# A change to a kernel

A Trainium2 kernel in raw Bass. Each change is traced through the code before it is run; then its result is given, and at the end why.

## The inputs

From the reference program:

~~~python
D_MODEL = 2048
BATCH = 1
SEQ = 256
DEPTH = 1
DEC_BATCH = 8
DEC_SEQ = 1
PAST_LEN = 2048
PAGE_SIZE = 128
RET_HEADS = 8
RET_DK = 128
RET_DV = 256
RET_QK = RET_HEADS * RET_DK
RET_V = RET_HEADS * RET_DV
RET_CHUNK = 128
ROPE_BASE = 10000.0
HG_HEADS = 8
HG_DK = 128
HG_DV = 128
HG_K = HG_HEADS * HG_DK
HG_V = HG_HEADS * HG_DV
HG_CHUNK = 16
D_FF = -(-8 * D_MODEL // (3 * 256)) * 256
EPS = 1e-6
IN_SIZES = [RET_QK, RET_QK, RET_V, RET_V, HG_K, HG_K, HG_V, HG_V, D_MODEL, D_MODEL]
IN_TOTAL = int(sum(IN_SIZES))
IN_OFFSETS = [int(o) for o in np.cumsum(IN_SIZES)[:-1]]
kernel_name = 'hybrid_retnet_hgrn2_step'
_drawn_inputs = setup_inputs
def setup_inputs(seed: int = 0) -> dict:
    key = jax.random.key(seed)
    ks = jax.random.split(key, 16)
    f32 = jnp.float32
    nrm = lambda k, shape, s: (jax.random.normal(k, shape, f32) * s)
    return {
        'x_prompt': nrm(ks[0], (BATCH, SEQ, D_MODEL), 1.0),
        'x_sample': nrm(ks[1], (DEC_BATCH, DEC_SEQ, D_MODEL), 1.0),
        'state_ret': nrm(ks[2], (DEPTH, DEC_BATCH, RET_HEADS, RET_DK, RET_DV), 0.5),
        'state_hgrn': nrm(ks[3], (DEPTH, DEC_BATCH, HG_HEADS, HG_DK, HG_DV), 0.5),
        'w_in': nrm(ks[4], (DEPTH, D_MODEL, IN_TOTAL), D_MODEL ** -0.5),
        'w_ret_out': nrm(ks[5], (DEPTH, RET_V, D_MODEL), RET_V ** -0.5),
        'w_hgrn_out': nrm(ks[6], (DEPTH, HG_V, D_MODEL), HG_V ** -0.5),
        'w_out': nrm(ks[7], (DEPTH, D_MODEL, D_MODEL), D_MODEL ** -0.5),
        'norm_mix': 1.0 + nrm(ks[8], (DEPTH, D_MODEL), 0.02),
        'norm_ffn': 1.0 + nrm(ks[9], (DEPTH, D_MODEL), 0.02),
        'hgrn_norm': 1.0 + nrm(ks[10], (DEPTH, HG_DV), 0.02),
        'hgrn_lb_logits': nrm(ks[11], (DEPTH + 1, HG_K), 0.5),
        'w_ffn_in': nrm(ks[12], (DEPTH, D_MODEL, 2 * D_FF), D_MODEL ** -0.5),
        'w_ffn_out': nrm(ks[13], (DEPTH, D_FF, D_MODEL), D_FF ** -0.5),
        'norm_final': 1.0 + nrm(ks[14], (D_MODEL,), 0.02),
    }
def setup_inputs(seed=0):
    import zlib
    import numpy as np
    out = dict(_drawn_inputs(seed))
    spreads = {}
    factors = {'norm_ffn': 4.061, 'hgrn_norm': 7.63, 'norm_final': 2.783}
    for name, (base, spread) in spreads.items():
        noise = np.random.default_rng([zlib.crc32(name.encode()), seed]).standard_normal(out[name].shape)
        drawn = base * np.exp(spread * noise) if base else spread * noise
        out[name] = __import__('jax').numpy.asarray(drawn.astype(out[name].dtype))
    for name, factor in factors.items():
        out[name] = (out[name] * factor).astype(out[name].dtype)
    return out
~~~

## The kernel

This version passes the check below. Parts that the changes do not touch are left out, as marked.

~~~python
from contextlib import ExitStack
import concourse.bass as bass
from concourse import mybir
ALU = mybir.AluOpType
ACT = mybir.ActivationFunctionType
F32 = mybir.dt.float32
F32R = mybir.dt.float32r
I32 = mybir.dt.int32
AX = mybir.AxisListType
P = 128
D = 2048
KT = D // P
NP = 256
NS = 8
T = NP + NS
H = 8
DK = 128
RV = 256
HV = 128
FF = 5632
FT = FF // P
EPS = 1e-6
NLEV = 7
RQ, RK, RVO, RG = 0, 1024, 2048, 4096
HQ, HF, HI, HG = 6144, 7168, 8192, 9216
GA, GB = 10240, 12288
RING = 4
CK = 4
WARM = 12
SLOT = 264
LINE = 256
HEAD_CHUNKS, MERGE_CHUNKS, PAIR_CHUNKS, IN_CHUNKS, OUT_CHUNKS = 20, 14, 4, 8, 11
C_MERGE = H * HEAD_CHUNKS
C_WOUT = C_MERGE + 8 * MERGE_CHUNKS
C_FIN = C_WOUT + 8 * PAIR_CHUNKS
C_FOUT = C_FIN + (FT // 2) * IN_CHUNKS
C_END = C_FOUT + 8 * OUT_CHUNKS
A_MERGE, B_MERGE = 3 * H, 2 * H
A_WOUT, B_WOUT = A_MERGE + 8, B_MERGE + 8
A_FIN, B_FIN = A_WOUT + 4, B_WOUT + 4
A_FOUT, B_FOUT = A_FIN + FT // 2, B_FIN + FT // 2
# ... lines 42 to 44 left out
K_ROPE = 0
K_MASK = K_ROPE + 4 * T
K_CARRY = K_MASK + H * P
K_LEVEL = K_CARRY + H * P
K_IDENT = K_LEVEL + NLEV * P
K_KDEC = K_IDENT + 2 * P
K_GAMMA = K_KDEC + 2 * H
K_SIZE = K_GAMMA + H
K_PIECES = (K_MASK, K_MASK + 3 * NP, K_MASK + 6 * NP, K_SIZE)
H_PHASE, RO_PHASE, HO_PHASE, M_PHASE, H2_PHASE, HID_PHASE = 192, 192, 192, 192, 192, 32
DVE_STORES = [(0, 2), (2, 2), (4, 2), (6, 2), (8, 1), (9, 1)]
POOL_STORES = [(10, 1), (11, 2), (13, 2), (15, 1)]
RES0 = 19
V_MIX, V_FFN, V_FINAL, V_HG, V_LB = 0, KT, 2 * KT, 3 * KT, 3 * KT + 1
V_SIZE = V_LB + 2 * H
def halves(ap, s):
    v = ap.rearrange("p (b two s) -> p b two s", two=2, s=s)
    return v[:, :, 0, :], v[:, :, 1, :]
def build(nc, consts, vectors, xT, w_in, w_ret, w_hg, w_out, w_fin, w_fout, s_ret, s_hg,
          yT, ret_p, hg_p, ret_s, hg_s):
    with ExitStack() as ctx:
        def sem(name):
            return ctx.enter_context(nc.semaphore(name))
        def alloc(stack, name, shape, dt=F32):
            return stack.enter_context(nc.sbuf_tensor(name, shape, dt))
        def at_phase(stack, name, shape, phase, dt=F32):
            gap = (phase - -(-nc.sbuf_base // 32) * 32) % LINE
            if gap:
                alloc(stack, f"{name}_gap", [P, gap // 4])
            return alloc(stack, name, shape, dt)
        def ring(name, dt=F32):
            slots = at_phase(ctx, name, [P, RING, CK, SLOT], 0, dt)
            return [slots[:, s, :, 0:256] for s in range(RING)]
        raw, hi, lo = ring("raw"), ring("hi", F32R), ring("lo", F32R)
        ones = alloc(ctx, "ones", [P, P])
        head_mean = alloc(ctx, "head_mean", [P, 2, 64])
        vec = alloc(ctx, "vec", [P, V_SIZE])
        rms_inv = alloc(ctx, "rms_inv", [P, T])
        epsilon = alloc(ctx, "epsilon", [P, 1])
        table_load = alloc(ctx, "table_load", [P, 2])
        early = ExitStack()
        h_hi = at_phase(early, "h_hi", [P, KT, T], H_PHASE, F32R)
        h_lo = at_phase(early, "h_lo", [P, KT, T], H_PHASE, F32R)
        ret_o = alloc(early, "ret_o", [P, 2 * H, T])
        hg_o = alloc(early, "hg_o", [P, H, T])
        heads = ExitStack()
        cst = alloc(heads, "cst", [P, K_SIZE])
        lb = alloc(heads, "lb", [P, H])
        omlb = alloc(heads, "omlb", [P, H])
        lb_tmp = alloc(heads, "lb_tmp", [P, 4, H])
        q_only = alloc(heads, "q_only", [P, 2, NS * 16 + 1])
        hq_only = alloc(heads, "hq_only", [P, 2, NS * 16 + 1])
        norm_tmp = ExitStack()
        x_in = alloc(norm_tmp, "x_in", [P, KT, T])
        x_sq = alloc(norm_tmp, "x_sq", [P, KT, T])
        norm_tmp.close()
        forget = alloc(heads, "forget", [P, T])
        hkey = alloc(heads, "hkey", [P, T])
        hkey_back = alloc(heads, "hkey_back", [P, P])
        hval_back = alloc(heads, "hval_back", [P, P])
        hquery = alloc(heads, "hquery", [P, T])
        hig = alloc(heads, "hig", [P, 2, T])
# ... lines 107 to 155 left out
        ro_hi = at_phase(merge, "ro_hi", [P, 2 * H, T], RO_PHASE, F32R)
        ro_lo = at_phase(merge, "ro_lo", [P, 2 * H, T], RO_PHASE, F32R)
        ho_hi = at_phase(merge, "ho_hi", [P, H, T], HO_PHASE, F32R)
        ho_lo = at_phase(merge, "ho_lo", [P, H, T], HO_PHASE, F32R)
        m_hi = at_phase(merge, "m_hi", [P, KT, T], M_PHASE, F32R)
        m_lo = at_phase(merge, "m_lo", [P, KT, T], M_PHASE, F32R)
        merge.close()
        early.close()
        late = ExitStack()
        x2 = alloc(late, "x2", [P, KT, T])
        sq = alloc(late, "sq", [P, 2, T])
        sq_sum = alloc(late, "sq_sum", [P, 2, T])
        gate_sig = alloc(late, "gate_sig", [P, 2, T])
        gate = alloc(late, "gate", [P, 2, T])
        gate_up = alloc(late, "gate_up", [P, 2, T])
        h2_f = alloc(late, "h2_f", [P, 2, T])
        h2_hi = at_phase(late, "h2_hi", [P, KT, T], H2_PHASE, F32R)
        h2_lo = at_phase(late, "h2_lo", [P, KT, T], H2_PHASE, F32R)
        hid_hi = at_phase(late, "hid_hi", [P, FT, T], HID_PHASE, F32R)
        hid_lo = at_phase(late, "hid_lo", [P, FT, T], HID_PHASE, F32R)
        late.close()
        c_rope = cst[:, K_ROPE:K_ROPE + 4 * T].rearrange("p (a c t) -> p a c t", a=2, c=2)
        c_ident = cst[:, K_IDENT:K_IDENT + P]
        c_level = cst[:, K_LEVEL:K_LEVEL + NLEV * P].bitcast(I32).rearrange("p (l b j) -> p l b j", l=NLEV, b=2)
        c_diag = cst[:, K_IDENT:K_IDENT + 2 * P].rearrange("p (b n) -> p b n", b=2)
        c_kdec = cst[:, K_KDEC:K_KDEC + 2 * H].rearrange("p (b h) -> p b h", b=2)
        def psum(name, banks):
            return ctx.enter_context(nc.psum_tensor(name, [P, banks, 512], F32))
        pA = psum("pA", 2)
        pB = psum("pB", 2)
        p4 = psum("p4", 1)
        p56 = psum("p56", 2)
        p7 = psum("p7", 1)
        pC = [p56[:, 0, 0:T], p56[:, 1, 0:T]]
        pD = [p4[:, 0, 0:T], p7[:, 0, 0:T]]
        pair_a = [pA[:, 0, 0:T], pA[:, 1, 0:T]]
        pair_b = [pB[:, 0, 0:T], pB[:, 1, 0:T]]
        raw_full = [sem(f"raw_full{i}") for i in range(RING)]
        raw_half = [sem(f"raw_half{i}") for i in range(RING)]
        hi_done = sem("hi_done")
        split_done = sem("split_done")
        chunk_used = sem("chunk_used")
        a_free, b_free = sem("a_free"), sem("b_free")
# ... lines 199 to 205 left out
        sumsq_done = sem("sumsq_done")
        std_done = sem("std_done")
        inv_done = sem("inv_done")
# ... lines 209 to 228 left out
        sample_outputs = sem("sample_outputs")
        outputs_squared = sem("outputs_squared")
        squares_summed = sem("squares_summed")
        o_root_inverted, o_inv_done = sem("o_root_inverted"), sem("o_inv_done")
        normed = sem("normed")
        state_in_ret, state_in_hg = sem("state_in_ret"), sem("state_in_hg")
        state_out = sem("state_out")
        prompt_out_ret, prompt_out_hg = sem("prompt_out_ret"), sem("prompt_out_hg")
        o_hi_done, o_split = sem("o_hi_done"), sem("o_split")
        ga_done, gb_done = sem("ga_done"), sem("gb_done")
        m_step = sem("m_step")
        m_hi_done, m_done = sem("m_hi_done"), sem("m_done")
        c_free, d_free = sem("c_free"), sem("d_free")
        x_again = sem("x_again")
        res_step = sem("res_step")
        h2_scaled, h2_hi_done, h2_done = sem("h2_scaled"), sem("h2_hi_done"), sem("h2_done")
        gate_sig_done = sem("gate_sig_done")
        gate_step = sem("gate_step")
        hid_hi_done, hid_done = sem("hid_hi_done"), sem("hid_done")
        y_gain = sem("y_gain")
        y_scaled, y_out = sem("y_scaled"), sem("y_out")
        inv_copied, y_scaled_by_pool = sem("inv_copied"), sem("y_scaled_by_pool")
        first_tile = sem("first_tile")
        ret_mid_full, ret_mid_done = sem("ret_mid_full"), sem("ret_mid_done")
        hg_mid_full, hg_mid_done = sem("hg_mid_full"), sem("hg_mid_done")
        hg_end_full, hg_end_done = sem("hg_end_full"), sem("hg_end_done")
        carried = sem("carried")
        x_first, first_raw = sem("x_first"), [sem(f"first_raw{i}") for i in range(3)]
        v_dram = nc.dram_tensor("v_rows", [H, NS, RV], F32, kind="Internal").ap()
        hv_dram = nc.dram_tensor("hv_rows", [H, NS, HV], F32, kind="Internal").ap()
        def rows(w):
            return w.rearrange("(c k p) n -> c p k n", k=CK, p=P)
        v_in, v_ret, v_hg, v_out = rows(w_in), rows(w_ret), rows(w_hg), rows(w_out)
        v_fin, v_fout = rows(w_fin), rows(w_fout)
        def half(i, first, col, t):
            return v_in[i][:, :, first + 1024 * t:][:, :, bass.ds(col, 128)]
        def stage_of(i, first):
            if first and 13 <= i <= 17:
                return (None, 13, 14, 15, 16)[i - 13]
            return i
        block = ctx.enter_context(nc.Block())
        @block.sync
        def _(sp):
            sp.sem_inc(prompt_out_ret, 16)
            sp.sem_inc(prompt_out_hg, 16)
            sp.sem_inc(state_out, 32)
            def load_x(i):
                sp.dma_start(x_in[:, 4 * i:4 * i + 4, :], xT[:, 4 * i:4 * i + 4, :]).then_inc(x_in_full[i], 16)
            def load(k, c, src):
                sp.wait_ge(split_done, c + 1)
                sp.dma_start(raw[k % RING], src).then_inc(raw_full[k % RING], 16)
            def load_halves(k, c, first, col, i=None):
                s, i = k % RING, k % 4 if i is None else i
                sp.wait_ge(split_done, c + 1)
                sp.dma_start(raw[s][:, :, 0:128], half(i, first, col, 0)).then_inc(raw_full[s], 16)
                sp.dma_start(raw[s][:, :, 128:256], half(i, first, col, 1)).then_inc(raw_half[s], 16)
            def columns(k, c, view, n, col, first=0):
                for i in range(n):
                    load(k + i, c + i, view[i][:, :, first:][:, :, bass.ds(col, 256)])
            def load_ret_states(h, part):
                if part == 0:
                    sp.wait_ge(state_out, h * 32 + 32)
                two = slice(2 * part, 2 * part + 2)
                sp.dma_start(S_ret[:, two, :], s_ret[two, bass.ds(h, 1), :, :].rearrange("b h d e -> d (b h) e")
                             ).then_inc(state_in_ret, 16)
            def load_hg_states(h, part):
                two = slice(2 * part, 2 * part + 2)
                sp.dma_start(S_hg[:, two, :], s_hg[two, bass.ds(h, 1), :, :].rearrange("b h d e -> d (b h) e")
                             ).then_inc(state_in_hg, 16)
            def load_consts(first, last, done):
                sp.dma_start(cst[:, first:last], consts[:, first:last]).then_inc(done, 16)
# ... lines 300 to 347 left out
            with sp.Fori(0, 4) as it:
                for u in range(2):
                    columns(4 * u, it * 8 + (C_WOUT + 4 * u), v_out, 4, it * 512, 256 * u)
                    if u == 0:
                        sp.wait_ge(chunk_used, C_WOUT + RING)
                        sp.dma_start(x2[:, bass.ds(it * 4, 4), :], xT[:, bass.ds(it * 4, 4), :]).then_inc(x_again, 16)
            with sp.Fori(0, FT // 2) as j:
                columns(0, j * 8 + C_FIN, v_fin, 4, j * 256)
# ... lines 356 to 364 left out
        def _(act):
            copy = nc.scalar.copy
            fn = nc.scalar.activation
            def split_hi(k, c, n, halves_in=None):
                for i in range(n):
                    s = (k + i) % RING
                    act.wait_ge(raw_full[s], 16 * ((c + i) // RING + 1) if isinstance(c, int)
                                else (c + i - s) * 4 + 16)
                    if halves_in is not None:
                        act.wait_ge(raw_half[s], halves_in)
                    act.wait_ge(chunk_used, c + (i + 1))
                    copy(hi[s], raw[s]).then_inc(hi_done, 1)
# ... lines 377 to 382 left out
            def square(i):
                fn(x_sq[:, 4 * i:4 * i + 4, :], x_in[:, 4 * i:4 * i + 4, :], ACT.Square).then_inc(x_squared, 1)
            def gained_tile_hi(k):
                return fn(h_hi[:, k, :], x_in[:, k, :], ACT.Copy, scale=vec[:, V_MIX + k:V_MIX + k + 1])
            def gained_hi(i):
                act.wait_ge(x_in_full[i], 16)
                for k in range(4 * i, 4 * i + 4):
                    last = gained_tile_hi(k)
                last.then_inc(h_hi_done, 1)
# ... lines 392 to 409 left out
            def rms_root(n):
                act.wait_ge(sumsq_done, n)
                fn(rms_inv[:], p4[:, 0, 0:T], ACT.Sqrt, bias=epsilon[:], scale=1.0 / D).then_inc(std_done, 1)
            def tail(i, h):
                if i == 0:
                    act.wait_ge(sample_outputs, h * 2)
                    fn(o_sq[:, 0:2, :], oT[:], ACT.Square).then_inc(outputs_squared, 1)
                    fn(o_sq[:, 2, :], ohT[:], ACT.Square).then_inc(outputs_squared, 1)
                elif i == 2:
                    act.wait_ge(p56_full, h * N56 + (SS2 + 1 - N56))
                    fn(o_root[:], p56[:, 0, 0:T], ACT.Sqrt, bias=epsilon[:]).then_inc(p56_free, 1)
            def spread_norms(h):
                act.wait_ge(o_root_inverted, h)
                for n in range(2):
                    for part in (slice(0, 64), slice(64, 128)):
                        copy(o_inv[part, n, :], o_root[64 * n:64 * n + 64, :]).then_inc(o_inv_done, 1)
            def gate_sigmoids(h):
                act.wait_ge(a_free, h * 3 + 2)
                fn(hq_sig[:], hqf[:, 0, :], ACT.Sigmoid).then_inc(hqf_sig, 1)
                fn(z_sig[:], hqf[:, 1, :], ACT.Sigmoid).then_inc(hqf_sig, 1)
                fn(z_nsig[:], hqf[:, 1, :], ACT.Sigmoid, scale=-1.0).then_inc(hqf_sig, 1)
            def head(h, first=False):
                c = h * HEAD_CHUNKS
                for i in range(HEAD_CHUNKS):
# ... lines 434 to 471 left out
                    if i == (12 if first else 9):
                        if first:
                            act.wait_ge(cst_in, 48)
                        act.wait_ge(state_in_ret, h * 64 + 64)
                        fn(S_ret[:], S_ret[:], ACT.Copy, scale=cst[:, bass.ds(h + K_GAMMA, 1)]).then_inc(ret_scaled, 1)
                    elif i == (17 if first else 10):
                        act.wait_ge(state_in_hg, h * 64 + 64)
# ... lines 479 to 483 left out
                    elif i == 7:
                        act.wait_ge(chunk_used, c + (8 + RING))
                        copy(qk_raw[:], pB[:, :, 0:T]).then_inc(qk_copied, 1)
                        copy(qk_swap[0:64], pB[64:128, :, 0:T]).then_inc(qk_copied, 1)
                        copy(qk_swap[64:128], pB[0:64, :, 0:T]).then_inc(b_free, 1)
                    elif step == 15:
                        act.wait_ge(b_free, h * 2 + 3)
                        copy(hval_back[:], hig[:, 0, P:NP][:, ::-1]).then_inc(hval_turned, 1)
                        fn(hg_sig[:], hig[:, 1, :], ACT.Sigmoid).then_inc(hg_sig_done, 1)
                        act.wait_ge(normed, h * 4 + 4)
                        act.wait_ge(p4_full, h * N4 + (OR1 + 1))
                        copy(oT[:, :, 0:NP], p4[:, 0, :].rearrange("p (e n) -> p e n", e=2)).then_inc(p4_free, 1)
                        act.wait_ge(p7_free, h * N7 + (SF1 + 2))
                        act.dma_start(hv_dram[bass.ds(h, 1)].rearrange("h b e -> (h b) e"), hv_row[0:NS]
# ... lines 498 to 500 left out
                    elif step == 16:
                        act.wait_ge(p7_full, h * N7 + (TI2 + 1))
                        copy(hval_nat[:], p7[:, 0, 0:256].rearrange("p (b e) -> p b e", b=2))
                        copy(kbar_nat[:], p7[:, 0, 256:512].rearrange("p (b e) -> p b e", b=2)).then_inc(p7_free, 1)
                        act.wait_ge(hv_row_out, h * 16 + 16)
                        act.dma_start(hv_all[:], hv_dram[bass.ds(h, 1)].broadcast_to([P, NS, HV])).then_inc(hv_all_in, 16)
                    elif step == 14:
                        act.wait_ge(ret_mid_full, h + 1)
                        copy(S_mid[:], pA[:, 0, 0:RV]).then_inc(ret_mid_done, 1)
                        act.wait_ge(v_row_out, h * 16 + 16)
                        act.dma_start(v_all[:], v_dram[bass.ds(h, 1)].broadcast_to([P, NS, RV])).then_inc(v_all_in, 16)
                    elif i == 18:
                        act.wait_ge(hg_mid_full, h + 1)
                        copy(hg_mid[:], pB[:, 0, 0:HV]).then_inc(hg_mid_done, 1)
                    if i == 18:
                        act.wait_ge(ret_updated, h + 1)
                        act.dma_start(ret_s[:, bass.ds(h, 1), :, :].rearrange("b h d e -> d (b h) e"), S_ret[:]
                                      ).then_inc(state_out, 16)
                    elif i == 19:
                        act.wait_ge(a_free, h * 3 + 4)
                        fn(rg_sig[:], rg_gate[:], ACT.Sigmoid).then_inc(rg_sig_done, 1)
                        act.wait_ge(p4_full, h * N4 + (OH3 + 1))
                        copy(ohT[:, 0:NP], p4[:, 0, 0:NP]).then_inc(p4_free, 1)
                        act.wait_ge(hg_end_done, h + 1)
                        act.dma_start(hg_p[bass.ds(h, 1)].rearrange("h d e -> (h d) e"), hg_stage[:]
                                      ).then_inc(prompt_out_hg, 16)
                        act.wait_ge(p7_full, h * N7 + (RD3 + 1))
                        copy(o_rows[:], p7[:, 0, 0:384]).then_inc(p7_free, 1)
                        act.wait_ge(hg_updated, h + 1)
                        act.dma_start(hg_s[:, bass.ds(h, 1), :, :].rearrange("b h d e -> d (b h) e"), S_hg[:]
                                      ).then_inc(state_out, 16)
            head(0, first=True)
            with act.Fori(1, H) as h:
                head(h)
            def merge_two(it, first=False):
                for u in range(2):
                    c = it * (2 * MERGE_CHUNKS) + (C_MERGE + u * MERGE_CHUNKS)
                    for i in range(MERGE_CHUNKS):
                        split_hi(u * MERGE_CHUNKS + 4 + i, c + (4 + i), 1)
                        if first and u == 0:
# ... lines 541 to 548 left out
                            if 4 <= i < 8:
                                k = 4 * (i - 4)
                                copy(ro_hi[:, k:k + 4, :], ret_o[:, k:k + 4, :]).then_inc(o_hi_done, 1)
                            elif 8 <= i < 10:
                                k = 4 * (i - 8)
                                copy(ho_hi[:, k:k + 4, :], hg_o[:, k:k + 4, :]).then_inc(o_hi_done, 1)
                        if i == 3:
                            act.wait_ge(a_free, it * 2 + (A_MERGE + u + 2))
                            fn(ga_sig[:], ga_sig[:], ACT.Sigmoid).then_inc(ga_done, 1)
                        elif i == 7:
                            act.wait_ge(b_free, it * 2 + (B_MERGE + u + 2))
                            fn(gb_sig[:], gb_sig[:], ACT.Sigmoid).then_inc(gb_done, 1)
                    act.wait_ge(m_step, it * 4 + (2 * u + 2))
                    copy(m_hi[:, bass.ds(it * 4 + 2 * u, 2), :], m_a[:]).then_inc(m_hi_done, 1)
            merge_two(0, first=True)
            with act.Fori(1, 4) as it:
                merge_two(it)
            with act.Fori(0, 4) as it:
                for u in range(2):
                    split_hi(4 + 4 * u, it * 8 + (C_WOUT + 4 + 4 * u), 4)
                    act.wait_ge(h2_scaled, it * 2 + (u + 1))
                    copy(h2_hi[:, bass.ds(it * 4 + 2 * u, 2), :], h2_f[:]).then_inc(h2_hi_done, 1)
            def gate_pair(j, first=False):
                split_hi(4, j * 8 + (C_FIN + 4), 4)
                if first:
                    rms_root(2)
                act.wait_ge(a_free, j + (A_FIN + 2))
                fn(gate_sig[:], gate[:], ACT.Sigmoid).then_inc(gate_sig_done, 1)
                split_hi(8, j * 8 + (C_FIN + 8), 4)
                act.wait_ge(gate_step, j * 2 + 2)
                copy(hid_hi[:, bass.ds(j * 2, 2), :], gate_up[:]).then_inc(hid_hi_done, 1)
            gate_pair(0, first=True)
            with act.Fori(1, FT // 2) as j:
                gate_pair(j)
            for c in range(C_FOUT + RING, C_END):
                split_hi(c, c, 1)
            fn(table_load[:, 0:1], epsilon[:], ACT.Sqrt)
            rms_root(3)
            act.wait_ge(inv_done, 3)
            copy(p7[:, 0, 0:T], rms_inv[:]).then_inc(inv_copied, 1)
            for n, (k, size) in enumerate(POOL_STORES):
                act.wait_ge(y_scaled_by_pool, n + 1)
                act.dma_start(yT[:, k:k + size, :], x2[:, k:k + size, :]).then_inc(y_out, 16)
            act.wait_ge(y_out, 16 * (len(DVE_STORES) + len(POOL_STORES)))
        @block.gpsimd
        def _(pool):
            tt = nc.gpsimd.tensor_tensor
            pool.sem_inc(normed, 4)
            nc.gpsimd.memset(q_only[:], 0.0).then_inc(query_rows_clear, 1)
            nc.gpsimd.memset(hq_only[:], 0.0).then_inc(query_rows_clear, 1)
            for n, k in ((1, 4), (2, 8)):
                pool.wait_ge(x_squared, n + 1)
                if n == 2:
                    pool.wait_ge(squares_added, 1)
                tt(x_sq[:, 0:4, :], x_sq[:, 0:4, :], x_sq[:, k:k + 4, :], ALU.add).then_inc(squares_added, 1)
            steps = 2 + 5 * NLEV + 3
            def last_outputs(h):
                pool.wait_ge(o_inv_done, h * 4)
                tt(oT[:], oT[:], o_inv[:, 0:1, :].broadcast_to([P, 2, T]), ALU.mult).then_inc(normed, 1)
                tt(ohT[:], ohT[:], o_inv[:, 1, :], ALU.mult).then_inc(normed, 1)
                pool.wait_ge(normed, h * 4 + 2)
                tt(ret_o[:, bass.ds(h * 2 - 2, 2), :], oT[:], rg_gate[:], ALU.mult).then_inc(normed, 1)
                tt(hg_o[:, bass.ds(h - 1, 1), :].rearrange("p h t -> p (h t)"), ohT[:], hg_gate[:], ALU.mult
                   ).then_inc(normed, 1)
            def levels(h, first=False):
                count = [0]
                def step(ins):
                    count[0] += 1
                    ins.then_inc(products, 1)
                    pool.wait_ge(products, h * steps + count[0])
                pool.wait_ge(forget_done, h * 3 + 3)
                tt(q_lev[0][:].rearrange("p (b s) -> p b s", s=1), halves(hquery[:, 0:NP], 1)[1],
                   halves(forget[:, 0:NP], 1)[1], ALU.mult).then_inc(products, 1)
                nc.gpsimd.tensor_copy(run_f[:], forget[:, 0:NP]).then_inc(products, 1)
                count[0] += 2
                step(nc.gpsimd.memset(run_g[:], 1.0))
# ... lines 625 to 635 left out
                        count[0] += 1
                    tt(kl0, k0[:, 0:n], g0[:, 0:n], ALU.mult).then_inc(products, 1)
                    count[0] += 1
                    step(tt(kl1, k0[:, n:], g0[:, n:], ALU.mult))
                    step(tt(g0, g0, f1[:, :, s - 1:s].broadcast_to(shape), ALU.mult))
                    step(tt(f1, f1, f0[:, :, s - 1:s].broadcast_to(shape), ALU.mult))
                    if i == 1 and not first:
                        last_outputs(h)
                tt(q_lev[NLEV][:], hquery[:, P:NP], run_f[:, P:NP], ALU.mult).then_inc(products, 1)
                tt(kbar[:, 0:P], hkey[:, 0:P], run_g[:, 0:P], ALU.mult).then_inc(products, 1)
                count[0] += 2
                step(tt(kbar[:, P:NP][:, ::-1], hkey[:, P:NP], run_g[:, P:NP], ALU.mult))
                assert count[0] == steps
            levels(0, first=True)
            with pool.Fori(1, H) as h:
                levels(h)
            for g in range(8):
                pool.wait_ge(res_step, RES0 + 2 * g + (1 if g < 7 else 3))
                tt(x2[:, 2 * g:2 * g + 2, :], x2[:, 2 * g:2 * g + 2, :],
                   vec[:, V_FINAL + 2 * g:V_FINAL + 2 * g + 2].rearrange("p (k a) -> p k a", a=1
                   ).broadcast_to([P, 2, T]), ALU.mult).then_inc(y_gain, 1)
            pool.wait_ge(inv_done, 3)
            pool.wait_ge(y_gain, 8)
            for k, size in POOL_STORES:
                tt(x2[:, k:k + size, :], x2[:, k:k + size, :], rms_inv[:].rearrange("p (a t) -> p a t", a=1
                   ).broadcast_to([P, size, T]), ALU.mult).then_inc(y_scaled_by_pool, 1)
        @block.vector
        def _(dve):
            tt, ts = nc.vector.tensor_tensor, nc.vector.tensor_scalar
            stt = nc.vector.scalar_tensor_tensor
            def split_lo(k, c, n):
                for i in range(n):
                    s = (k + i) % RING
                    dve.wait_ge(hi_done, c + (i + 1))
                    tt(lo[s], raw[s], hi[s].bitcast(F32), ALU.subtract).then_inc(split_done, 1)
            dve.sem_inc(split_done, RING)
            nc.vector.memset(epsilon[:], EPS).then_inc(setup_done, 1)
            nc.vector.memset(ones[:], 1.0).then_inc(setup_done, 1)
            nc.vector.memset(head_mean[:, 0, :], 1.0 / RV).then_inc(setup_done, 1)
            nc.vector.memset(head_mean[:, 1, :], 1.0 / HV).then_inc(setup_done, 1)
            dve.wait_ge(vec_in, 16)
            logits = vec[:, V_LB:V_LB + 2 * H].rearrange("p (r h) -> p r h", r=2)
            tt(lb_tmp[:, 0, :], logits[:, 0, :], logits[:, 1, :], ALU.max).then_inc(lb_max, 1)
# ... lines 679 to 681 left out
            def gained_tile_lo(k):
                return stt(h_lo[:, k, :], x_in[:, k, :], vec[:, V_MIX + k:V_MIX + k + 1],
                           h_hi[:, k, :].bitcast(F32), ALU.mult, ALU.subtract)
            def gained_lo(i):
                dve.wait_ge(h_hi_done, 4 + i)
                for k in range(4 * i, 4 * i + 4):
                    last = gained_tile_lo(k)
                last.then_inc(h_done, 1)
# ... lines 690 to 707 left out
            def lower_bounds():
                dve.wait_ge(lb_exp, 1)
                tt(lb_tmp[:, 3, :], lb_tmp[:, 1, :], lb_tmp[:, 2, :], ALU.add).then_inc(lb_step, 1)
                dve.wait_ge(lb_step, 1)
                nc.vector.reciprocal(lb_tmp[:, 0, :], lb_tmp[:, 3, :]).then_inc(lb_step, 1)
                dve.wait_ge(lb_step, 2)
                tt(lb[:], lb_tmp[:, 1, :], lb_tmp[:, 0, :], ALU.mult).then_inc(lb_step, 1)
                dve.wait_ge(lb_step, 3)
                ts(omlb[:], lb[:], -1.0, 1.0, ALU.mult, ALU.add).then_inc(lb_step, 1)
            def add_squares(out, other, n):
                dve.wait_ge(x_squared, n)
                dve.wait_ge(squares_added, n - 2)
                tt(out, out, other, ALU.add).then_inc(squares_added, 1)
            def rms_reciprocal(n):
                dve.wait_ge(std_done, n)
                nc.vector.reciprocal(rms_inv[:], rms_inv[:]).then_inc(inv_done, 1)
                dve.wait_ge(inv_done, n)
            inv_pair = rms_inv[:].rearrange("p (a t) -> p a t", a=1).broadcast_to([P, 2, T])
            def place_queries(out, q):
                return nc.vector.tensor_copy(
                    out[:, :, 0:128].rearrange("p r (g j) -> p r g j", g=4)[:, :, :, 0],
                    q.rearrange("p (r g) -> p r g", r=2)).then_inc(queries_placed, 1)
            def level_psum(n):
                return p56[:, n // 4, (n % 4) * P:(n % 4) * P + P].rearrange("p (k j) -> p k j", k=2)
            def tail(i, h):
                if i == 0:
                    dve.wait_ge(p4_full, h * N4 + (TO4 + 1 - N4))
                    of_sample = p4[:, 0, 0:384].rearrange("p (e g r) -> p e r g", e=3, g=4)[:, :, 0:2]
                    nc.vector.tensor_copy(oT[:, :, NP:T].rearrange("p e (r g) -> p e r g", r=2), of_sample[:, 0:2]
                                          ).then_inc(sample_outputs, 1)
                    nc.vector.tensor_copy(ohT[:, NP:T].rearrange("p (r g) -> p r g", r=2), of_sample[:, 2]
                                          ).then_inc(sample_outputs, 1)
                    dve.wait_ge(sample_outputs, h * 2)
                    dve.sem_inc(p4_free, 1)
                    dve.wait_ge(outputs_squared, h * 2 - 1)
                    tt(o_sq[:, 0, :], o_sq[:, 0, :], o_sq[:, 1, :], ALU.add).then_inc(squares_summed, 1)
            def invert_norms(h):
                dve.wait_ge(p56_free, h * N56 + (SS2 + 2 - N56))
                nc.vector.reciprocal(o_root[:], o_root[:]).then_inc(o_root_inverted, 1)
            def forget_gates(h):
                dve.wait_ge(hqf_sig, h * 3 + 3)
                ts(forget[:], z_sig[:], omlb[:, bass.ds(h, 1)], lb[:, bass.ds(h, 1)], ALU.mult, ALU.add
                   ).then_inc(forget_done, 1)
                ts(hkey[:], z_nsig[:], omlb[:, bass.ds(h, 1)], None, ALU.mult).then_inc(forget_done, 1)
                dve.wait_ge(a_free, h * 3 + 2)
                tt(hquery[:], hqf[:, 0, :], hq_sig[:], ALU.mult).then_inc(forget_done, 1)
            def gate_parts(h, first=False):
                ts(hkey_back[:], z_nsig[:, P:NP][:, ::-1], omlb[:, bass.ds(h, 1)], None, ALU.mult).then_inc(hkey_turned, 1)
                dve.wait_ge(forget_done, h * 3 + 3)
                if first:
                    dve.wait_ge(query_rows_clear, 2)
                place_queries(hq_only, hquery[:, NP:T])
            def head(h, first=False):
                c = h * HEAD_CHUNKS
                for i in range(HEAD_CHUNKS):
# ... lines 763 to 880 left out
            def merge_two(it, first=False):
                for u in range(2):
                    c = it * (2 * MERGE_CHUNKS) + (C_MERGE + u * MERGE_CHUNKS)
                    for i in range(MERGE_CHUNKS):
# ... lines 885 to 891 left out
                        if first and u == 0:
# ... lines 893 to 895 left out
                            elif i == 3:
                                dve.wait_ge(o_inv_done, 4 * H)
                                tt(oT[:], oT[:], o_inv[:, 0:1, :].broadcast_to([P, 2, T]), ALU.mult).then_inc(normed, 1)
                                tt(ohT[:], ohT[:], o_inv[:, 1, :], ALU.mult).then_inc(normed, 1)
                                dve.wait_ge(normed, H * 4 + 1)
# ... lines 901 to 909 left out
                        if i == 11:
                            dve.wait_ge(chunk_used, c + (12 + RING))
                            dve.wait_ge(ga_done, it * 2 + (u + 1))
                            tt(m_a[:], p56[:, :, 0:T], ga_sig[:], ALU.mult).then_inc(c_free, 1)
                        elif i == 13:
                            dve.wait_ge(chunk_used, c + (14 + RING))
# ... lines 916 to 924 left out
            with dve.Fori(1, 4) as it:
                merge_two(it)
            nc.vector.memset(sq_sum[:], 0.0).then_inc(res_step, 1)
            def squares(x_pair, base):
                tt(sq[:], x_pair, x_pair, ALU.mult).then_inc(res_step, 1)
                dve.wait_ge(res_step, base + 1)
                tt(sq_sum[:], sq_sum[:], sq[:], ALU.add).then_inc(res_step, 1)
            with dve.Fori(0, 4) as it:
                for u in range(2):
# ... lines 934 to 940 left out
                    tt(h2_f[:], x_pair, vec[:, bass.ds(it * 4 + (V_FFN + 2 * u), 2)].rearrange("p (k a) -> p k a", a=1
                       ).broadcast_to([P, 2, T]), ALU.mult).then_inc(h2_scaled, 1)
                    dve.wait_ge(res_step, it * 4 + (2 * u + 1))
                    squares(x_pair, it * 4 + (2 * u + 1))
# ... lines 945 to 947 left out
            dve.wait_ge(res_step, 17)
            tt(sq_sum[:, 0, :], sq_sum[:, 0, :], sq_sum[:, 1, :], ALU.add).then_inc(res_step, 1)
            def gate_pair(j, first=False):
                split_lo(4, j * 8 + (C_FIN + 4), 4)
                if first:
                    rms_reciprocal(2)
                    nc.vector.memset(sq_sum[:], 0.0).then_inc(res_step, 1)
                dve.wait_ge(chunk_used, j * 8 + (C_FIN + 4 + RING))
                tt(gate[:], pA[:, :, 0:T], inv_pair, ALU.mult).then_inc(a_free, 1)
# ... lines 957 to 970 left out
            for g in range(8):
# ... lines 972 to 975 left out
                if g == 7:
                    for t in range(2):
                        if t == 0:
                            dve.wait_ge(first_tile, 8)
                        else:
                            dve.wait_ge(chunk_used, C_END + RING)
                        tt(x2[:, 14 + t, :], psum_pair[:, t, 0:T], x2[:, 14 + t, :], ALU.add).then_inc(free, 1)
                        dve.wait_ge(free, used + 5 + t)
                        tt(sq[:, t, :], x2[:, 14 + t, :], x2[:, 14 + t, :], ALU.mult).then_inc(res_step, 1)
                    break
                dve.wait_ge(chunk_used, C_FOUT + (g + 1) * OUT_CHUNKS + RING)
                x_pair = x2[:, 2 * g:2 * g + 2, :]
                tt(x_pair, psum_pair[:, :, 0:T], x_pair, ALU.add).then_inc(free, 1)
                dve.wait_ge(free, used + g // 2 + 2)
                tt(sq[:], x_pair, x_pair, ALU.mult).then_inc(res_step, 1)
                dve.wait_ge(res_step, RES0 + 2 * g + 1)
                tt(sq_sum[:], sq_sum[:], sq[:], ALU.add).then_inc(res_step, 1)
                if g == 6:
                    dve.wait_ge(res_step, RES0 + 14)
                    tt(sq_sum[:, 0, :], sq_sum[:, 0, :], sq_sum[:, 1, :], ALU.add).then_inc(res_step, 1)
            dve.wait_ge(std_done, 3)
            nc.vector.reciprocal(rms_inv[:], rms_inv[:]).then_inc(inv_done, 1)
            dve.wait_ge(inv_done, 3)
            dve.wait_ge(y_gain, 8)
            for n, (k, size) in enumerate(DVE_STORES):
                factor = rms_inv[:].rearrange("p (a t) -> p a t", a=1) if n == 0 else p7[:, :, 0:T]
                if n == 1:
                    dve.wait_ge(inv_copied, 1)
                tt(x2[:, k:k + size, :], x2[:, k:k + size, :], factor.broadcast_to([P, size, T]), ALU.mult
                   ).then_inc(y_scaled, 1)
        @block.tensor
        def _(pe):
            mm, transpose = nc.tensor.matmul, nc.tensor.transpose
            def use_chunk(k, c, i, n, outs, a_hi, a_lo, in_turn=False):
                s = k % RING
                pe.wait_ge(split_done, c + (RING + 1))
                for q in range(2 * CK):
                    t, j = (q // CK, q % CK) if in_turn else (q % 2, q // 2)
                    kt = CK * i + j
                    w_hi, w_lo = hi[s][:, j, t * P:t * P + P], lo[s][:, j, t * P:t * P + P]
                    mm(outs[t][:, ::-1], w_hi, a_hi[:, kt, ::-1], start=(kt == 0), stop=False)
                    mm(outs[t][:, ::-1], w_hi, a_lo[:, kt, ::-1], start=False, stop=False)
                    last = mm(outs[t][:, ::-1], w_lo, a_hi[:, kt, ::-1], start=False, stop=(kt == CK * n - 1))
                    if in_turn and q == CK - 1:
                        last.then_inc(first_tile, 1)
                last.then_inc(chunk_used, 1)
            def group(k, c, n, outs, a_hi, a_lo, ready=None, in_turn=False):
                for i in range(n):
                    if ready:
                        pe.wait_ge(ready[0], CK * (i + 1) // ready[1])
                    use_chunk(k + i, c + i, i, n, outs, a_hi, a_lo, in_turn and i == n - 1)
# ... lines 1027 to 1032 left out
            steps = 2 + 5 * NLEV + 3
            def natural(out, src, width, second=None):
                for b in range(2):
                    block = src[:, b * P:b * P + P] if second is None or b == 0 else second
                    last = transpose(out[:, b * width:b * width + 128], block, c_ident)
                return last
            def row_of(out, samples):
                return transpose(out, samples, c_ident)
# ... lines 1041 to 1055 left out
            def attend(i, h):
                if i == 13:
                    pe.wait_ge(p7_free, h * N7 + (TK0 + 1))
                    pe.wait_ge(rotated, h * 3 + 3)
                    natural(p7[:, 0, 0:256], qk[:, 1, :], 128).then_inc(p7_full, 1)
                    pe.wait_ge(p4_free, h * N4 + (SC0 + 1))
                    for b in range(2):
# ... lines 1063 to 1071 left out
                elif i == 14:
                    pe.wait_ge(p7_free, h * N7 + (TK0 + 2))
                    pe.wait_ge(p56_free, h * N56 + (TV0 + 2))
                    pe.wait_ge(a_free, h * 3 + 3)
                    mm(pA[:, 0, 0:RV], kd_nat[:, 0, :], v_nat[:, 0, :], start=True, stop=True).then_inc(ret_mid_full, 1)
                elif i == 15:
                    pe.wait_ge(p4_free, h * N4 + (OR1 + 1))
# ... lines 1079 to 1089 left out
                    pe.wait_ge(b_free, h * 2 + 3)
                    row_of(p7[0:NS, 0, 384:512], hig[:, 0, NP:T]).then_inc(p7_full, 1)
                elif i == 16:
                    pe.wait_ge(products, h * steps + steps)
# ... lines 1094 to 1096 left out
                    natural(p7[:, 0, 0:256], hig[:, 0, :], 128, second=hval_back[:])
                    natural(p7[:, 0, 256:512], kbar, 128).then_inc(p7_full, 1)
                    pe.wait_ge(p4_free, h * N4 + (R2 + 1))
                    for b in range(2):
# ... lines 1101 to 1108 left out
                elif i == 18:
                    pe.wait_ge(p7_free, h * N7 + (TI2 + 2))
                    pe.wait_ge(b_free, h * 2 + 3)
                    mm(pB[:, 0, 0:HV], kbar_nat[:, 0, :], hval_nat[:, 0, :], start=True, stop=True).then_inc(hg_mid_full, 1)
                elif i == 19:
                    pe.wait_ge(p4_free, h * N4 + (OH3 + 1))
# ... lines 1115 to 1147 left out
            def sum_x_squares():
                pe.wait_ge(squares_added, 4)
                for k in range(2):
                    last = mm(p4[:, 0, 0:T], ones[:], x_sq[:, k, :], start=(k == 0), stop=(k == 1))
                last.then_inc(sumsq_done, 1)
            def first_head():
                pe.wait_ge(a_free, 1)
# ... lines 1155 to 1170 left out
            def head(h):
                c = h * HEAD_CHUNKS
                for g, (pair, free, used) in enumerate((
                        (pair_a, a_free, h * 3 + 1), (pair_b, b_free, h * 2 + 1), (pair_a, a_free, h * 3 + 2),
                        (pair_b, b_free, h * 2 + 2), (pair_a, a_free, h * 3 + 3))):
                    pe.wait_ge(free, used)
                    if g == 1:
                        pe.wait_ge(hg_end_done, h)
                    for i in range(4):
                        use_chunk(4 * g + i, c + (4 * g + i), i, 4, pair, h_hi, h_lo)
                        tail(4 * g + i, h)
                        attend(4 * g + i, h)
            first_head()
            with pe.Fori(1, H) as h:
                head(h)
            def merge_two(it, first=False):
                for u in range(2):
                    c = it * (2 * MERGE_CHUNKS) + (C_MERGE + u * MERGE_CHUNKS)
# ... lines 1189 to 1214 left out
                group(0, it * 8 + C_WOUT, 4, pair_a, m_hi, m_lo, ready=(m_done, 2))
                pe.wait_ge(b_free, it + (B_WOUT + 1))
                group(4, it * 8 + (C_WOUT + 4), 4, pair_b, m_hi, m_lo)
            def total_squares():
                mm(p4[:, 0, 0:T], ones[:], sq_sum[:, 0, :], start=True, stop=True).then_inc(sumsq_done, 1)
            def gate_pair(j, first=False):
                pe.wait_ge(a_free, j + (A_FIN + 1))
                group(0, j * 8 + C_FIN, 4, pair_a, h2_hi, h2_lo, ready=(h2_done, 2) if first else None)
                if first:
                    pe.wait_ge(res_step, 1 + 17)
                    total_squares()
                pe.wait_ge(b_free, j + (B_FIN + 1))
                group(4, j * 8 + (C_FIN + 4), 4, pair_b, h2_hi, h2_lo)
            gate_pair(0, first=True)
            with pe.Fori(1, FT // 2) as j:
                gate_pair(j)
            for g in range(8):
                pair, free, used = ((pair_a, a_free, A_FOUT), (pair_b, b_free, B_FOUT))[g % 2]
                pe.wait_ge(free, used + g // 2 + 1)
                group(g * OUT_CHUNKS, C_FOUT + g * OUT_CHUNKS, OUT_CHUNKS, pair, hid_hi, hid_lo,
                      ready=(hid_done, 2) if g == 0 else None, in_turn=True)
            pe.wait_ge(res_step, RES0 + 15)
            mm(p4[:, 0, 0:T], ones[:], sq_sum[:, 0, :], start=True, stop=False)
            pe.wait_ge(res_step, RES0 + 16)
            mm(p4[:, 0, 0:T], ones[:], sq[:, 0, :], start=False, stop=False)
            pe.wait_ge(res_step, RES0 + 17)
            mm(p4[:, 0, 0:T], ones[:], sq[:, 1, :], start=False, stop=True).then_inc(sumsq_done, 1)
def constants(np):
    half = DK // 2
    inv_freq = (np.float32(10000.0) ** (-np.arange(half, dtype=np.float32) / np.float32(half))).astype(np.float32)
    pos = np.concatenate([np.arange(NP), np.full(NS, 2048)]).astype(np.float32)
    ang = (pos[None, :] * inv_freq[:, None]).astype(np.float32).astype(np.float64)
    cos = np.concatenate([np.cos(ang), np.cos(ang)])
    sin = np.concatenate([-np.sin(ang), np.sin(ang)])
    scale = DK ** -0.5
    rope = np.stack([cos, sin, cos * scale, sin * scale], axis=1).reshape(P, 4 * T)
    gamma = 1.0 - 2.0 ** (-5.0 - np.arange(H, dtype=np.float64))
    m, n = np.arange(P)[:, None], np.arange(P)[None, :]
    mask = np.where(n >= m, gamma[:, None, None] ** np.maximum(n - m, 0), 0.0)
    carry = gamma[:, None] ** (np.arange(P)[None, :] - (P - 1.0))
    j = np.arange(64)[None, :]
    level = []
    for i in range(NLEV):
        s = 1 << i
        n_of = (j // s) * 2 * s + s + j % s
        seen = (m // (2 * s) == n_of // (2 * s)) & (m % (2 * s) < s)
        level += [seen, seen[::-1]]
    kdec = gamma[None, None, :] ** (NP - 1 - (np.arange(2)[None, :, None] * P + np.arange(P)[:, None, None]))
    c = np.zeros((P, K_SIZE), np.float32)
    c[:, K_ROPE:K_ROPE + 4 * T] = rope
    c[:, K_MASK:K_MASK + H * P] = mask.transpose(1, 0, 2).reshape(P, H * P)
    c[:, K_CARRY:K_CARRY + H * P] = carry.reshape(1, H * P)
    c[:, K_LEVEL:K_LEVEL + NLEV * P] = np.concatenate(level, axis=1)
    c[:, K_IDENT:K_IDENT + 2 * P] = np.concatenate([np.eye(P), np.eye(P)[::-1]], axis=1)
    c[:, K_KDEC:K_KDEC + 2 * H] = kdec.reshape(P, 2 * H)
    c[:, K_GAMMA:K_GAMMA + H] = gamma[None, :]
    return c
def kernel(**inputs):
# ... lines 1273 to 1276 left out
    def tiled(v):
        return v.reshape(-1, P).T
# ... lines 1279 to 1292 left out
    aps = [nc.dram_tensor(f"in_{n}", v.shape, F32, kind="ExternalInput").ap() for n, v in arrays.items()]
    aps += [nc.dram_tensor(f"out_{n}", s, F32, kind="ExternalOutput").ap() for n, s in outs.items()]
# ... lines 1295 to 1301 left out
~~~

## The check

Each version is built for the chip and then run in the instruction-level simulator with its race detector on. The run must end, and the outputs must be finite and agree with the reference within bounds. A version can fail by a data race, a semaphore race, a deadlock, NaN or inf, wrong values, a read of memory that it has not written, or a refusal by the build. The simulator fills memory that was never written with NaN and refuses most reads of bytes that still belong to an earlier tile.

## Change 1, to the kernel above

~~~diff
--- before.py
+++ after.py
@@ -13,6 +13,7 @@
 NP = 256
 NS = 8
 T = NP + NS
+QUARTER = T // 4
 H = 8
 DK = 128
 RV = 256
@@ -82,6 +83,7 @@
         rms_inv = alloc(ctx, "rms_inv", [P, T])
         epsilon = alloc(ctx, "epsilon", [P, 1])
         table_load = alloc(ctx, "table_load", [P, 2])
+        inv_quarters = alloc(ctx, "inv_quarters", [P, QUARTER])
         early = ExitStack()
         h_hi = at_phase(early, "h_hi", [P, KT, T], H_PHASE, F32R)
         h_lo = at_phase(early, "h_lo", [P, KT, T], H_PHASE, F32R)
@@ -247,7 +249,7 @@
         hid_hi_done, hid_done = sem("hid_hi_done"), sem("hid_done")
         y_gain = sem("y_gain")
         y_scaled, y_out = sem("y_scaled"), sem("y_out")
-        inv_copied, y_scaled_by_pool = sem("inv_copied"), sem("y_scaled_by_pool")
+        inv_copied, y_scaled_by_pool, inv_spread = sem("inv_copied"), sem("y_scaled_by_pool"), sem("inv_spread")
         first_tile = sem("first_tile")
         ret_mid_full, ret_mid_done = sem("ret_mid_full"), sem("ret_mid_done")
         hg_mid_full, hg_mid_done = sem("hg_mid_full"), sem("hg_mid_done")
@@ -583,9 +585,10 @@
             for c in range(C_FOUT + RING, C_END):
                 split_hi(c, c, 1)
             fn(table_load[:, 0:1], epsilon[:], ACT.Sqrt)
-            rms_root(3)
-            act.wait_ge(inv_done, 3)
-            copy(p7[:, 0, 0:T], rms_inv[:]).then_inc(inv_copied, 1)
+            act.wait_ge(sumsq_done, 3)
+            fn(inv_quarters[:], p4[:, 0, 0:QUARTER], ACT.Sqrt, bias=epsilon[:], scale=1.0 / D).then_inc(std_done, 1)
+            act.wait_ge(inv_spread, 2)
+            copy(rms_inv[:], p56[:, 0, 0:T]).then_inc(inv_copied, 1)
             for n, (k, size) in enumerate(POOL_STORES):
                 act.wait_ge(y_scaled_by_pool, n + 1)
                 act.dma_start(yT[:, k:k + size, :], x2[:, k:k + size, :]).then_inc(y_out, 16)
@@ -654,7 +657,7 @@
                 tt(x2[:, 2 * g:2 * g + 2, :], x2[:, 2 * g:2 * g + 2, :],
                    vec[:, V_FINAL + 2 * g:V_FINAL + 2 * g + 2].rearrange("p (k a) -> p k a", a=1
                    ).broadcast_to([P, 2, T]), ALU.mult).then_inc(y_gain, 1)
-            pool.wait_ge(inv_done, 3)
+            pool.wait_ge(inv_copied, 1)
             pool.wait_ge(y_gain, 8)
             for k, size in POOL_STORES:
                 tt(x2[:, k:k + size, :], x2[:, k:k + size, :], rms_inv[:].rearrange("p (a t) -> p a t", a=1
@@ -994,14 +997,11 @@
                     dve.wait_ge(res_step, RES0 + 14)
                     tt(sq_sum[:, 0, :], sq_sum[:, 0, :], sq_sum[:, 1, :], ALU.add).then_inc(res_step, 1)
             dve.wait_ge(std_done, 3)
-            nc.vector.reciprocal(rms_inv[:], rms_inv[:]).then_inc(inv_done, 1)
-            dve.wait_ge(inv_done, 3)
+            nc.vector.reciprocal(inv_quarters[:], inv_quarters[:]).then_inc(inv_done, 1)
             dve.wait_ge(y_gain, 8)
-            for n, (k, size) in enumerate(DVE_STORES):
-                factor = rms_inv[:].rearrange("p (a t) -> p a t", a=1) if n == 0 else p7[:, :, 0:T]
-                if n == 1:
-                    dve.wait_ge(inv_copied, 1)
-                tt(x2[:, k:k + size, :], x2[:, k:k + size, :], factor.broadcast_to([P, size, T]), ALU.mult
+            dve.wait_ge(inv_spread, 1)
+            for k, size in DVE_STORES:
+                tt(x2[:, k:k + size, :], x2[:, k:k + size, :], p7[:, :, 0:T].broadcast_to([P, size, T]), ALU.mult
                    ).then_inc(y_scaled, 1)
         @block.tensor
         def _(pe):
@@ -1233,12 +1233,25 @@
                 pe.wait_ge(free, used + g // 2 + 1)
                 group(g * OUT_CHUNKS, C_FOUT + g * OUT_CHUNKS, OUT_CHUNKS, pair, hid_hi, hid_lo,
                       ready=(hid_done, 2) if g == 0 else None, in_turn=True)
+            def quarter_sums(src, start=False, stop=False):
+                for q in range(4):
+                    last = mm(p4[32 * q:32 * q + 32, 0, 0:QUARTER], ones[:, 0:32], src[:, QUARTER * q:QUARTER * (q + 1)],
+                              start=start, stop=stop, tile_position=(0, 32 * q))
+                return last
+            def spread_quarters(out):
+                for q in range(4):
+                    last = mm(out[:, 0, QUARTER * q:QUARTER * (q + 1)], ones[32 * q:32 * q + 1, :],
+                              inv_quarters[32 * q:32 * q + 1, :], start=True, stop=True, tile_position=(32 * q, 0))
+                return last
             pe.wait_ge(res_step, RES0 + 15)
-            mm(p4[:, 0, 0:T], ones[:], sq_sum[:, 0, :], start=True, stop=False)
+            quarter_sums(sq_sum[:, 0, :], start=True)
             pe.wait_ge(res_step, RES0 + 16)
-            mm(p4[:, 0, 0:T], ones[:], sq[:, 0, :], start=False, stop=False)
+            quarter_sums(sq[:, 0, :])
             pe.wait_ge(res_step, RES0 + 17)
-            mm(p4[:, 0, 0:T], ones[:], sq[:, 1, :], start=False, stop=True).then_inc(sumsq_done, 1)
+            quarter_sums(sq[:, 1, :], stop=True).then_inc(sumsq_done, 1)
+            pe.wait_ge(inv_done, 3)
+            spread_quarters(p7).then_inc(inv_spread, 1)
+            spread_quarters(p56).then_inc(inv_spread, 1)
 def constants(np):
     half = DK // 2
     inv_freq = (np.float32(10000.0) ** (-np.arange(half, dtype=np.float32) / np.float32(half))).astype(np.float32)
~~~

### Trace

1. The hunks in diff order.
 - `QUARTER = T // 4` is 264 / 4 = 66, with no remainder.
 - `inv_quarters` is a new `[P, 66]` F32 buffer of 264 bytes per partition in `ctx`, after `table_load`.
 - `inv_spread` is a new semaphore.
 - ACT tail: the third root now reads `p4[:, 0, 0:66]` and writes `inv_quarters`. The copy to `p7` becomes a copy from `p56[:, 0, 0:T]` into `rms_inv`.
 - Pool tail: the wait becomes `inv_copied` at 1.
 - DVE tail: the reciprocal works on `inv_quarters`, and every final multiply reads `p7` after `inv_spread` reaches 1.
 - PE tail: three full-width sums become 3 × 4 column-tiled matmuls into `p4`. Then 4 row-tiled matmuls go into `p7` and 4 into bank 0 of `p56`.

2. Space, taking base 0 and 32-byte starts.
 - The three rings end at 50688, `ones` at 51200, `head_mean` at 51712, `vec` (260 bytes) at 51972 and rounded 52000, `rms_inv` at 53056, `epsilon` rounded 53088, `table_load` rounded 53120.
 - The new buffer ends at 53384, rounded 53408.
 - `x2` ends at 70304 and six 2112-byte buffers end at 82976. Phase 192 adds 160, giving 83136.
 - `h2_hi` and `h2_lo` end at 116928. Phase 32 adds 96, giving 117024.
 - `hid_hi` (46464) ends at 163488, the gap of 128 gives 163616, and `hid_lo` ends at 210080.
 - The Trainium skill on SBUF gives about 208 KiB usable. That leaves about 2,700 bytes.
 - In `early`, 53408 has phase 160, so `h_hi` starts at 53440 where it started at 53184. That is 256 bytes of growth. The head and merge totals include unprinted buffers and cannot be formed.

3. Does each quarter of the sum land where the root reads it? `mm(p4[32 * q:32 * q + 32, 0, 0:QUARTER], ones[:, 0:32], src[:, QUARTER * q:QUARTER * (q + 1)]` has K=128, M=32, N=66.
 - q=0 puts the sums of columns 0..65 on partitions 0..31.
 - q=1 puts columns 66..131 on 32..63.
 - q=2 puts columns 132..197 on 64..95.
 - q=3 puts columns 198..263 on 96..127.
 Every partition of `p4[:, 0, 0:66]` is written, so the 128-partition root reads no stale row. Each output starts at its column tile 32q, and the operands start at row 0, matching `(0, 32 * q)`.

4. Does one quarter's `start=True` erase another's accumulation? The clear covers the bank on the quadrants written, and each quarter has its own quadrant. First pass: four clears and overwrites from `sq_sum[:, 0, :]`. Second pass: `start=False` adds `sq[:, 0, :]`. Last pass: adds `sq[:, 1, :]`. No `start=True` comes between, so all three contributions survive. Different column tiles may use one bank on disjoint partitions at once.

5. The sources of those passes are gated at `RES0 + 15`, 16 and 17, that is 34, 35 and 36, unchanged. The DVE increments at g=6 supply 34, and the two single-tile squares at g=7 supply 35 and 36. `sumsq_done` is attached to q=3 of the last pass. The Trainium skill states that matmuls complete in program order, so that increment covers the earlier quarters too.

6. Root and reciprocal. ACT waits `sumsq_done` 3, reads `p4` and increments `std_done` to 3. DVE waits `dve.wait_ge(std_done, 3)`, inverts in place and brings `inv_done` to 3. PE waits `pe.wait_ge(inv_done, 3)` before reading `inv_quarters`. Writer, in-place update and reader are chained. ACT's operands are PSUM input and SBUF output with a `[P,1]` bias, which is legal.

7. Could removing DVE's own `inv_done` wait expose anything? DVE no longer reads the reciprocal itself. Its next data read is `p7`, after `dve.wait_ge(inv_spread, 1)`, whose increment follows PE's `inv_done` wait. The path through PE replaces the removed wait.

8. Values of the spread. Partition 32q of `inv_quarters` holds the inverses for columns 66q..66q+65. With K=1, ones times that row gives `out[:, 0, 66q:66q+66]` on all 128 partitions. For q=0 that is columns 0..65, for q=2 132..197, for q=3 198..263. The bank is filled for 0..263. A later `start=True` clears bits only, so earlier columns keep their data. `ones` is F32 and so is `inv_quarters`; multiplying by one introduces no different formula.

9. What orders the four spread matmuls among themselves? They use `ones[32 * q:32 * q + 1, :]` and `tile_position=(32 * q, 0)`, so they sit on row tiles 0, 32, 64 and 96. All write partitions 0..127 of the single bank `p7`. No wait stands between q=0 and q=1, q=1 and q=2, or q=2 and q=3.
 The Trainium skill on PSUM says different row tiles cannot access one PSUM bank at the same time and that software must synchronise them. It reports that two such writes to one bank and quadrant raise `PSUM_COLLISION` at four or more fp32 columns. Here each writes 66 columns. The TensorE page adds that such tiles run concurrently, with starts about 4 ns apart. In-order completion is therefore no protection: the writes overlap while streaming.

10. The column ranges are disjoint. Does that save the group? No: the collision goes by bank and quadrant, and disjoint addresses in one bank still collide. `spread_quarters(p56)` repeats the pattern in bank 0 of `p56`, again with only the last matmul incrementing `inv_spread`. Step 4's exemption does not carry over, since it concerned column tiles on separate quadrants.

11. Earlier users of `p7` and `p56`. The visible merge reader of `p56` increments `c_free`, and later work flows through `m_a`, `m_hi` and the projections before this tail. Some readers of `p7` are in left-out parts of `merge_two` and are not judged.

12. `rms_inv` is now overwritten by ACT. Its visible prior reader is DVE's gate multiply, which increments `a_free`; PE waits for `used + g // 2 + 1` before the output groups and reaches `inv_spread` afterwards. ACT waits `act.wait_ge(inv_spread, 2)`, so the overwrite follows that read. Pool waits `inv_copied` 1 before its reads.

13. Bank traffic after the spread: when DVE starts on `p7` at `inv_spread` 1, PE writes only `p56`. ACT reads `p56` only at 2. Each final multiply has one PSUM input, and Pool touches only SBUF. `x2` tiles 0..9 belong to DVE and 10..15 to Pool, both after `y_gain` 8.

14. The dependency chain PE, ACT, DVE, PE, then DVE and ACT is acyclic, and Pool follows ACT, so nothing hangs. The arithmetic also agrees with the reference. The fault that remains is step 9's: unsynchronised writes from different row tiles into one bank, met first in `p7` and again in `p56`. The forecast is a PSUM bank conflict. The doubt is whether the simulator's detector reports overlap between two TensorE instructions on one queue; if it treats queue order as enough, this version would pass.

Verdict before the run: it fails with a data race (chance of passing: 46 in 100).

### Result

The version failed with a data race.

~~~text
PsumBankConflict: PSUM bank conflict (core 0): PE WRITE(p7) and the earlier PE WRITE(p7) both use PSUM bank 7, partitions 0-31, and nothing orders them: the earlier instruction is PE instruction #14124 and engine PE is only synchronized with PE instructions through #14123. PSUM collision: two Tensor Engine matmuls from different row tiles (stationary operands at SBUF partitions 0 and 32, tiling mode 32x128) write the same PSUM bank quadrant (partitions 0-127 and 0-127) without ordering. The PE array runs different row tiles of one tiling mode concurrently; on trn2 this is NRT error 1004 (PSUM_COLLISION) at 4 or more fp32 columns per matmul and silently wrong sums at 1-2 columns.
Prior Instruction I-9577 :  PE Matmult wait:S[inv_done]>=3 out=[dt.float32@p7_set:[[512, 128], [1, 66]]] in=[dt.float32@inv_quarters_set:[[66, 1], [1, 66]], dt.float32@ones_set:[[128, 1], [1, 128]]] start_tensor_calc=True stop_tensor_calc=True tile_size=(32, 128) tile_position=(0, 0) 
Current Instruction I-9578 :  PE Matmult out=[dt.float32@p7_set+66:[[512, 128], [1, 66]]] in=[dt.float32@inv_quarters_set+2112:[[66, 1], [1, 66]], dt.float32@ones_set+4096:[[128, 1], [1, 128]]] start_tensor_calc=True stop_tensor_calc=True tile_size=(32, 128) tile_position=(32, 0) 
~~~

## Trying a fix

Step 9 found it: I-9577 and I-9578 are q=0 and q=1 of `spread_quarters(p7)`, with operands at partitions 0 and 32 and one bank 7. Each matmul must complete before the next, so each needs an increment and a PE wait, in `p56` too.

~~~diff
--- before.py
+++ after.py
@@ -588,5 +588,5 @@
             act.wait_ge(sumsq_done, 3)
             fn(inv_quarters[:], p4[:, 0, 0:QUARTER], ACT.Sqrt, bias=epsilon[:], scale=1.0 / D).then_inc(std_done, 1)
-            act.wait_ge(inv_spread, 2)
+            act.wait_ge(inv_spread, 8)
             copy(rms_inv[:], p56[:, 0, 0:T]).then_inc(inv_copied, 1)
             for n, (k, size) in enumerate(POOL_STORES):
@@ -1000,5 +1000,5 @@
             nc.vector.reciprocal(inv_quarters[:], inv_quarters[:]).then_inc(inv_done, 1)
             dve.wait_ge(y_gain, 8)
-            dve.wait_ge(inv_spread, 1)
+            dve.wait_ge(inv_spread, 4)
             for k, size in DVE_STORES:
                 tt(x2[:, k:k + size, :], x2[:, k:k + size, :], p7[:, :, 0:T].broadcast_to([P, size, T]), ALU.mult
@@ -1239,9 +1239,10 @@
                               start=start, stop=stop, tile_position=(0, 32 * q))
                 return last
-            def spread_quarters(out):
+            def spread_quarters(out, before):
                 for q in range(4):
-                    last = mm(out[:, 0, QUARTER * q:QUARTER * (q + 1)], ones[32 * q:32 * q + 1, :],
-                              inv_quarters[32 * q:32 * q + 1, :], start=True, stop=True, tile_position=(32 * q, 0))
-                return last
+                    mm(out[:, 0, QUARTER * q:QUARTER * (q + 1)], ones[32 * q:32 * q + 1, :],
+                       inv_quarters[32 * q:32 * q + 1, :], start=True, stop=True, tile_position=(32 * q, 0)
+                       ).then_inc(inv_spread, 1)
+                    pe.wait_ge(inv_spread, before + q + 1)
             pe.wait_ge(res_step, RES0 + 15)
             quarter_sums(sq_sum[:, 0, :], start=True)
@@ -1251,6 +1252,6 @@
             quarter_sums(sq[:, 1, :], stop=True).then_inc(sumsq_done, 1)
             pe.wait_ge(inv_done, 3)
-            spread_quarters(p7).then_inc(inv_spread, 1)
-            spread_quarters(p56).then_inc(inv_spread, 1)
+            spread_quarters(p7, 0)
+            spread_quarters(p56, 4)
 def constants(np):
     half = DK // 2
~~~

Each spread matmul now completes before the next row tile starts. `inv_spread` counts 1 to 4 for `p7` and 5 to 8 for `p56`, so DVE waits for 4 and ACT for 8. PE's wait for 4 orders the later increments after those DVE counts. No buffer grows. The remaining risk is a second fault behind the first, in the `p56` writes or the overwrite of `rms_inv`, whose last readers are likely ordered. Chance of passing: 88 in 100.

The patched version passed the check.

The run confirms that the waits order the four `p7` and four `p56` writes; it was not repeated on a chip. The patch cures the fault and gives up the overlap of row tiles in each bank. "Each matmul must complete before the next" is too strong: q=3 of `p7` and q=0 of `p56` use different banks. "each needs an increment and a PE wait" is too strong for the eighth matmul: ACT counts its increment, but no PE instruction follows its wait.

## Why change 1 failed

The rule is that matmuls of different row tiles of one tiling mode must not write one PSUM bank and quadrant unordered, whichever columns they name.

Before the change, ACT's copy filled `p7`, and the last three sums went into `p4` with the whole `ones[:]` as stationary operand, so each of these three matmuls used all 128 rows and queue order was enough.

A chip would be harmed: the message gives error 1004 at four or more fp32 columns per matmul, and each of these writes 66.

The trace in hindsight. The forecast before the first run was right, though at 46 in 100 only narrowly. Step 9 decided it. The result settles step 14's doubt: the checker does report two unordered TensorE writes on one queue to one bank and quadrant when they come from different row tiles of one tiling mode. Step 10's repeat in `p56` was not reached in the failing version, which stopped at `p7`; the patched version orders both groups. The column-tiled `quarter_sums` that steps 3 and 4 cleared stays in the patched version, which passed. Step 11 left the readers of `p7` in left-out lines of `merge_two` unjudged. Step 12 and the try's "likely ordered" cover only the visible readers of `rms_inv`; any in left-out lines cannot be traced here, and the patched run reported no race on it.

To carry over. When a change puts matmuls on different row tiles, check that no two matmuls of different row tiles of one tiling mode write the same PSUM bank and quadrant unordered. Disjoint columns and in-order completion do not protect them, while column tiles on separate quadrants may share a bank.
